# Expert-retrieval block: double-buffered key-score loads, bf16 one-hot tiles and a three-part bf16 split of the gates

A Trainium2 kernel in raw Bass, reviewed for correctness before it was run.

## The reference

~~~python
import jax, jax.numpy as jnp
from jax import lax
import numpy as np
D_MODEL = 1024
BATCH = 1
SEQ = 512
DEPTH = 1
HGRN_HEADS = 4
HGRN_HEAD_DIM = 128
HGRN_WIDTH = HGRN_HEADS * HGRN_HEAD_DIM
HGRN_CHUNK = 64
FOX_HEADS = 8
FOX_HEAD_DIM = 64
FOX_WIDTH = FOX_HEADS * FOX_HEAD_DIM
FOX_QBLOCK = 128
PEER_HEADS = 8
PEER_DK = 256
PEER_DK_HALF = PEER_DK // 2
N_KEYS = 128
N_EXPERTS = N_KEYS * N_KEYS
PEER_TOPK = 16
PEER_CHUNK = 128
RMS_EPS = 1e-6
_IN_SIZES = (HGRN_WIDTH, HGRN_WIDTH, HGRN_WIDTH, HGRN_WIDTH,
             FOX_WIDTH, FOX_WIDTH, FOX_WIDTH, FOX_HEADS,
             D_MODEL, D_MODEL)
IN_WIDTH = sum(_IN_SIZES)
IN_SPLITS = tuple(int(v) for v in np.cumsum(_IN_SIZES)[:-1])
kernel_name = "hgrn2_fox_gated_peer_block"
def rms_norm(x, w):
    xf = x.astype(jnp.float32)
    y = xf * lax.rsqrt(jnp.mean(xf * xf, axis=-1, keepdims=True) + RMS_EPS)
    return (y * w.astype(jnp.float32)).astype(x.dtype)
def hgrn2_mixer(q, f_logit, i, g, lb, norm_w):
    B, S, _ = q.shape
    C, H, dh = HGRN_CHUNK, HGRN_HEADS, HGRN_HEAD_DIM
    n_chunks = S // C
    f32 = jnp.float32
    qf = jax.nn.silu(q.astype(f32))
    f = lb + (1.0 - lb) * jax.nn.sigmoid(f_logit.astype(f32))
    log_f = jnp.log(f)
    k = 1.0 - f
    def to_chunks(t):
        return t.reshape(B, n_chunks, C, H, dh).transpose(1, 0, 3, 2, 4)
    qc, kc, vc, lfc = to_chunks(qf), to_chunks(k), to_chunks(i.astype(f32)), to_chunks(log_f)
    causal = jnp.tril(jnp.ones((C, C), dtype=bool))
    def step(state, inp):
        qb, kb, vb, lfb = inp
        cum = jnp.cumsum(lfb, axis=-2)
        diff = cum[..., :, None, :] - cum[..., None, :, :]
        decay = jnp.exp(jnp.where(causal[:, :, None], diff, -jnp.inf))
        scores = jnp.einsum('bhtk,bhsk,bhtsk->bhts', qb, kb, decay)
        o = jnp.einsum('bhts,bhsv->bhtv', scores, vb) \
            + jnp.einsum('bhtk,bhkv->bhtv', qb * jnp.exp(cum), state)
        last = cum[..., -1:, :]
        new_state = jnp.exp(last[..., 0, :])[..., None] * state \
            + jnp.einsum('bhsk,bhsv->bhkv', kb * jnp.exp(last - cum), vb)
        return new_state, o
    s0 = jnp.zeros((B, H, dh, dh), f32)
    _, o = lax.scan(step, s0, (qc, kc, vc, lfc))
    o = o.transpose(1, 0, 3, 2, 4).reshape(B, S, H, dh)
    o = o * lax.rsqrt(jnp.mean(o * o, axis=-1, keepdims=True) + RMS_EPS)
    o = o * norm_w.astype(f32).reshape(H, dh)
    o = o.reshape(B, S, HGRN_WIDTH) * jax.nn.silu(g.astype(f32))
    return o.astype(q.dtype)
def fox_attention(q, k, v, f_logit, f_bias):
    B, S, _ = q.shape
    H, dh, QB = FOX_HEADS, FOX_HEAD_DIM, FOX_QBLOCK
    nb = S // QB
    log_f = jax.nn.log_sigmoid(f_logit.astype(jnp.float32) + f_bias.astype(jnp.float32))
    c = jnp.cumsum(log_f, axis=1).transpose(0, 2, 1)
    scale = dh ** -0.5
    qh = q.reshape(B, S, H, dh).transpose(0, 2, 1, 3) * scale
    kh = k.reshape(B, S, H, dh).transpose(0, 2, 1, 3)
    vh = v.reshape(B, S, H, dh).transpose(0, 2, 1, 3)
    q_blocks = qh.reshape(B, H, nb, QB, dh).transpose(2, 0, 1, 3, 4)
    cq_blocks = c.reshape(B, H, nb, QB).transpose(2, 0, 1, 3)
    key_pos = jnp.arange(S)
    def block(args):
        qb, cqb, bi = args
        s = jnp.einsum('bhqd,bhkd->bhqk', qb, kh).astype(jnp.float32)
        s = s + cqb[..., :, None] - c[..., None, :]
        q_pos = bi * QB + jnp.arange(QB)
        mask = key_pos[None, :] <= q_pos[:, None]
        p = jax.nn.softmax(jnp.where(mask, s, -jnp.inf), axis=-1)
        return jnp.einsum('bhqk,bhkd->bhqd', p.astype(vh.dtype), vh)
    o = lax.map(block, (q_blocks, cq_blocks, jnp.arange(nb)))
    return o.transpose(1, 0, 3, 2, 4).reshape(B, S, FOX_WIDTH)
def peer_ffn(x, w_q, sub_keys, u_table, v_table):
    B, S, D = x.shape
    T = B * S
    xt = x.reshape(T, D)
    q = (xt @ w_q).reshape(T, PEER_HEADS, 2, PEER_DK_HALF)
    s = jnp.einsum('thpd,hpnd->thpn', q, sub_keys).astype(jnp.float32)
    s1, i1 = lax.top_k(s[:, :, 0], PEER_TOPK)
    s2, i2 = lax.top_k(s[:, :, 1], PEER_TOPK)
    cand = (s1[..., :, None] + s2[..., None, :]).reshape(T, PEER_HEADS, PEER_TOPK * PEER_TOPK)
    cand_idx = (i1[..., :, None] * N_KEYS + i2[..., None, :]).reshape(T, PEER_HEADS, PEER_TOPK * PEER_TOPK)
    top_s, pos = lax.top_k(cand, PEER_TOPK)
    idx = jnp.take_along_axis(cand_idx, pos, axis=-1)
    gates = jax.nn.softmax(top_s, axis=-1).astype(x.dtype)
    nc = T // PEER_CHUNK
    HK = PEER_HEADS * PEER_TOPK
    def chunk(args):
        xc, ic, gc = args
        u = u_table[ic]
        a = jax.nn.gelu(jnp.einsum('cd,ced->ce', xc, u), approximate=False) * gc
        return jnp.einsum('ce,ced->cd', a, v_table[ic])
    out = lax.map(chunk, (xt.reshape(nc, PEER_CHUNK, D),
                          idx.reshape(nc, PEER_CHUNK, HK),
                          gates.reshape(nc, PEER_CHUNK, HK)))
    return out.reshape(B, S, D)
def setup_inputs(seed: int = 0) -> dict:
    key = jax.random.key(seed)
    ks = jax.random.split(key, 16)
    f32 = jnp.float32
    nrm = lambda k, shape, s: jax.random.normal(k, shape, f32) * s
    return {
        "x": nrm(ks[0], (BATCH, SEQ, D_MODEL), 1.0),
        "norm_mix_w": 1.0 + nrm(ks[1], (DEPTH, D_MODEL), 0.02),
        "w_in": nrm(ks[2], (DEPTH, D_MODEL, IN_WIDTH), D_MODEL ** -0.5),
        "hgrn_lb_logits": nrm(ks[3], (DEPTH + 1, HGRN_WIDTH), 0.5),
        "hgrn_norm_w": 1.0 + nrm(ks[4], (DEPTH, HGRN_WIDTH), 0.02),
        "fox_f_bias": 2.0 + nrm(ks[5], (DEPTH, FOX_HEADS), 0.5),
        "w_branch_hgrn": nrm(ks[6], (DEPTH, HGRN_WIDTH, D_MODEL), HGRN_WIDTH ** -0.5),
        "w_branch_fox": nrm(ks[7], (DEPTH, FOX_WIDTH, D_MODEL), FOX_WIDTH ** -0.5),
        "w_out": nrm(ks[8], (DEPTH, D_MODEL, D_MODEL), D_MODEL ** -0.5),
        "norm_ffn_w": 1.0 + nrm(ks[9], (DEPTH, D_MODEL), 0.02),
        "peer_w_q": nrm(ks[10], (DEPTH, D_MODEL, PEER_HEADS * PEER_DK), D_MODEL ** -0.5),
        "peer_sub_keys": nrm(ks[11], (DEPTH, PEER_HEADS, 2, N_KEYS, PEER_DK_HALF), PEER_DK_HALF ** -0.5),
        "peer_u": nrm(ks[12], (DEPTH, N_EXPERTS, D_MODEL), D_MODEL ** -0.5),
        "peer_v": nrm(ks[13], (DEPTH, N_EXPERTS, D_MODEL), 0.5),
        "norm_final_w": 1.0 + nrm(ks[14], (D_MODEL,), 0.02),
    }
def reference(x, norm_mix_w, w_in, hgrn_lb_logits, hgrn_norm_w, fox_f_bias, w_branch_hgrn,
              w_branch_fox, w_out, norm_ffn_w, peer_w_q, peer_sub_keys, peer_u, peer_v,
              norm_final_w):
    lb_all = jnp.cumsum(jax.nn.softmax(hgrn_lb_logits.astype(jnp.float32), axis=0), axis=0)
    h = x
    for l in range(DEPTH):
        xn = rms_norm(h, norm_mix_w[l])
        proj = xn @ w_in[l]
        hq, hf, hi, hg, fq, fk, fv, ff, ga, gb = jnp.split(proj, IN_SPLITS, axis=-1)
        a = hgrn2_mixer(hq, hf, hi, hg, lb_all[l], hgrn_norm_w[l])
        b = fox_attention(fq, fk, fv, ff, fox_f_bias[l])
        merged = jax.nn.sigmoid(ga) * (a @ w_branch_hgrn[l]) \
            + jax.nn.sigmoid(gb) * (b @ w_branch_fox[l])
        h = h + merged @ w_out[l]
        h = h + peer_ffn(rms_norm(h, norm_ffn_w[l]), peer_w_q[l], peer_sub_keys[l],
                         peer_u[l], peer_v[l])
    return rms_norm(h, norm_final_w)
_drawn_inputs = setup_inputs
def setup_inputs(seed=0):
    import zlib
    import numpy as np
    out = dict(_drawn_inputs(seed))
    spreads = {}
    factors = {'hgrn_norm_w': 3.012, 'norm_final_w': 2.874}
    for name, (base, spread) in spreads.items():
        noise = np.random.default_rng([zlib.crc32(name.encode()), seed]).standard_normal(out[name].shape)
        drawn = base * np.exp(spread * noise) if base else spread * noise
        out[name] = __import__('jax').numpy.asarray(drawn.astype(out[name].dtype))
    for name, factor in factors.items():
        out[name] = (out[name] * factor).astype(out[name].dtype)
    return out
~~~

## The kernel before

This version passed the check below.

Parts that the change does not touch are left out, as marked.

~~~python
import concourse.bass as bass
from concourse import mybir
from contextlib import ExitStack
F32 = mybir.dt.float32
F32R = mybir.dt.float32r
BF16 = mybir.dt.bfloat16
U32 = mybir.dt.uint32
ALU = mybir.AluOpType
ACT = mybir.ActivationFunctionType
AX = mybir.AxisListType
P = 128
D = 1024
T = 512
KD = D // P
NT = T // P
HH, HF = 4, 8
DHF = 64
PH = 8
NK = 128
NC = NK
TOPK = 16
EPS = 1e-6
W = KD * P
LOWEST = -3.0e38
RAW, SPL = 4, 8
LEAD = 4
LOAD_LEAD = 7
COL_HF = [512 + P * i for i in range(4)]
COL_HQ = [P * i for i in range(4)]
COL_HI = [1024 + P * i for i in range(4)]
COL_FV = [3072 + P * i for i in range(4)]
COL_FF = [3584]
COL_FQ = [2048 + P * i for i in range(4)]
COL_FK = [2560 + P * i for i in range(4)]
COL_GATES = [3592 + P * i for i in range(16)]
COL_HG = [1536 + P * i for i in range(4)]
COLS = COL_HF + COL_HQ + COL_HI + COL_FV + COL_FF + COL_FQ + COL_FK + COL_GATES + COL_HG
N_IN = len(COLS)
HF0, HQ0, HI0, FV0, FF0, FQ0, FK0, GA0, HG0 = 0, 4, 8, 12, 16, 17, 21, 25, 41
BR0 = N_IN
WO0 = BR0 + KD
WQ0 = WO0 + KD
NQ = PH * 2
U0 = WQ0 + NQ
V0 = U0 + NC
N_UNITS = V0 + NC
LEVELS = 7
EV_DIAG, EV_OFFX, EV_OFFY, EV_OUT, EV = 7, 8, 9, 10, 11
HG_STEP0 = 12
FX_STEP0 = 26
PT_OFF = [0, 512, 896, 1152]
PT_LEN = [512, 384, 256, 128]
P_OFF = [0, 128, 384, 768]
TB = 32
QUAD = 4
TILE_LINKS = 59
def exp_events(e):
    return (e // EV) * 8 + min(e % EV, 7) + (1 if e % EV > EV_OFFX else 0)
def hgrn_slots(n):
    lo = 2 * (n - HG_STEP0)
    return [e for e in (lo, lo + 1) if 0 <= e < EV * HH]
def exp_slot(e):
    return ((e // EV) * LEVELS + e % EV) % 3
def build(nc, xT, w_in, norm_mix, lb_logits, hgrn_norm, fox_bias, w_a, w_b, w_out, norm_ffn, w_q, keys,
          u_t, v_tab, norm_final, c_f32, c_mask, c_iota, yT):
    gates_d = nc.dram_tensor("gates_raw", (16, P, T), F32, kind="Internal").ap()
    scores_d = nc.dram_tensor("key_scores", (NT, P, NQ, NK), F32, kind="Internal").ap()
    gelu_d = nc.dram_tensor("gelu_ux", (NC, P, T), F32, kind="Internal").ap()
    dense_d = nc.dram_tensor("dense_gates", (T // TB, P, NC * TB), F32, kind="Internal").ap()
    outer = ExitStack()
    def sb(ctx, name, shape, dt=F32):
        return ctx.enter_context(nc.sbuf_tensor(name, shape, dt))
    def sem(name):
        return outer.enter_context(nc.semaphore(name))
    with outer:
# ... lines 76 to 82 left out
        bank = [outer.enter_context(nc.psum_tensor(f"bank{i}", [P, T], F32)) for i in range(8)]
# ... lines 84 to 99 left out
        def load_unit(sp, n):
# ... lines 101 to 110 left out
            elif n < U0:
                sp.dma_start(raw[:, s, :].rearrange("p (k c) -> p k c", k=KD), unit_source(n)) \
                    .then_inc(unit_loaded[s], 16)
            else:
                sp.dma_start(raw[:, s, :], unit_source(n)).then_inc(unit_loaded[s], 16)
        def loads_before(n, s):
            return sum(2 if BR0 <= m < WO0 else 1 for m in range(s, n + 1, RAW))
        def last_step(n):
            return n | 3 if HI0 <= n < FF0 else n
        def split_hi(eng, n, group=None):
            s = n % RAW
            extra = 0 if group is None else group * (16 // RAW)
            more = 0 if group is None else group
            eng.wait_ge(unit_loaded[s], extra + 16 * loads_before(n, s))
            if n >= SPL:
                eng.wait_ge(unit_used, more + last_step(n - SPL) + 1)
            eng.activation(spl[:, 0, n % SPL, :], raw[:, s, :], ACT.Copy).then_inc(hi_done, 1)
        def split_lo(eng, n, group=None):
            more = 0 if group is None else group
            eng.wait_ge(hi_done, more + n + 1)
            eng.tensor_tensor(spl[:, 1, n % SPL, :], raw[:, n % RAW, :],
                              spl[:, 0, n % SPL, :].bitcast(F32), ALU.subtract).then_inc(lo_done, 1)
        def passes(out, w_hi, w_lo, x_hi, x_lo, first, last):
            nc.tensor.matmul(out, w_hi, x_hi, start=first, stop=False)
# ... lines 135 to 144 left out
        ctx = ExitStack()
        with ctx:
            kc = sb(ctx, "kc", [P, 8, T])
            late = sb(ctx, "late", [P, KD, T])
            fk = sb(ctx, "fk", [P, 4, T])
            lev = sb(ctx, "lev", [P, 3, T])
            s_diag = sb(ctx, "s_diag", [P, NT, P])
            s_off = sb(ctx, "s_off", [P, 6, P])
            off_q = sb(ctx, "off_q", [P, 4, P])
# ... lines 154 to 233 left out
            def act_fox_exp(act_e, h):
                for i in (3, 2, 1, 0):
                    act_e.wait_ge(fx_max, 4 * h + (4 - i if i > 1 else 4))
                    if h >= 1 and i == 3:
                        act_e.wait_ge(fx_tr, 4 * h)
# ... lines 239 to 241 left out
            def fox_scores(i):
                if i == 3:
                    return bank[4][:, :]
                if i == 2:
                    return bank[5][:, 0:384]
                return bank[6][:, 0:256] if i == 1 else bank[6][:, 256:384]
            def fox_tr_bank(j):
                return bank[[7, 4, 5, 6][j]][:, 0:PT_LEN[j]]
            def hgrn_exp(act_e, e):
# ... lines 251 to 257 left out
                elif l == EV_OFFX:
                    if h == 0:
                        act_e.wait_ge(f_scan, HH)
                    if h >= 1:
                        act_e.wait_ge(hg_mm, EV * (h - 1) + EV_OFFY + 1)
                    c = cum[:, h, :].rearrange("p (i x) -> p i x", i=NT)
                    act_e.activation(off_q[:, 0:2, :], c[:, 1:3, :], ACT.Exp)
                    act_e.activation(off_q[:, 3, :], c[:, 3, :], ACT.Exp)
# ... lines 266 to 270 left out
            def _(act_e):
# ... lines 272 to 284 left out
                for n in range(N_IN):
# ... lines 286 to 308 left out
                    elif n < HG0:
# ... lines 310 to 312 left out
                        act_e.activation(spill[:, g % 2, :], pr[:, :], ACT.Copy).then_inc(proj_out[n % 2], 1)
                    else:
                        if n - HG0 >= 2:
                            act_e.wait_ge(proj_out[n % 2], n // 2)
# ... lines 317 to 327 left out
                    if 0 <= h < 2 * HF:
                        if h % 2 == 0:
                            act_fox_exp(act_e, h // 2)
                        else:
                            for j in range(4):
                                act_e.wait_ge(fx_tr, 4 * (h // 2) + j + 1)
# ... lines 334 to 346 left out
            def _(dve):
# ... lines 348 to 357 left out
                link(dve.tensor_tensor(lbt[:, 2, :], lbt[:, 0, :], lbt[:, 4, :], ALU.subtract))
                dve.tensor_tensor(lbt[:, 3, :], lbt[:, 1, :], lbt[:, 4, :], ALU.subtract).then_inc(lb_diff, 1)
                dve.wait_ge(mean_mm, 1)
                dve.tensor_scalar(lev[:, 0, :], bank[4][:, :], 1.0 / D, EPS, ALU.mult, ALU.add) \
# ... lines 362 to 364 left out
                for k in range(KD):
# ... lines 366 to 368 left out
                    if k >= 1:
                        dve.wait_ge(xn_hi, k)
                        dve.tensor_tensor(act[:, 1, k - 1, :], late[:, k - 1, :],
                                          act[:, 0, k - 1, :].bitcast(F32), ALU.subtract).then_inc(xn_lo, 1)
                dve.wait_ge(xn_hi, KD)
                dve.tensor_tensor(act[:, 1, KD - 1, :], late[:, KD - 1, :],
                                  act[:, 0, KD - 1, :].bitcast(F32), ALU.subtract).then_inc(xn_lo, 1)
                dve.wait_ge(lb_exp, 1)
                link(dve.tensor_tensor(lbt[:, 5, :], lbt[:, 2, :], lbt[:, 3, :], ALU.add))
# ... lines 378 to 381 left out
                def pre1(e):
# ... lines 383 to 389 left out
                    dve.tensor_tensor(o[:, :, 1, :], c[:, :, 1, :], mid, ALU.subtract)
                    dve.tensor_tensor(o[:, :, 0, :], mid, c[:, :, 0, :], ALU.subtract).then_inc(hg_diff, 1)
                def pre2(e):
                    if e >= EV * HH:
# ... lines 394 to 525 left out
            def _(pe):
# ... lines 527 to 597 left out
                def fox_transposes(h):
                    if h >= 1:
                        pe.wait_ge(fx_out, h)
                    pe.wait_ge(fx_norm, 4 * (h + 1))
                    for j in range(NT):
                        for i in range(j, NT):
                            ins = nc.tensor.transpose(fox_tr_bank(j)[:, (i - j) * P:(i - j + 1) * P],
                                                      probs[:, P_OFF[i] + j * P:P_OFF[i] + (j + 1) * P], ident)
                        ins.then_inc(fx_tr, 1)
                def fox_pv(h):
                    pe.wait_ge(fx_trout, 4 * (h + 1))
                    for j in range(NT):
                        ins = nc.tensor.matmul(bank[7][0:DHF, j * P:T], fv[:, j, h * DHF:(h + 1) * DHF],
                                               probs_t[:, PT_OFF[j]:PT_OFF[j] + PT_LEN[j]],
                                               start=j == 0, stop=j == NT - 1)
                    ins.then_inc(fx_pv, 1)
                for n in range(N_IN):
# ... lines 615 to 634 left out
        ctx = ExitStack()
        with ctx:
            abs_ = sb(ctx, "ab_split", [P, 2, KD, T], F32R)
            gate = sb(ctx, "gate", [P, 2, 2, T])
# ... lines 639 to 642 left out
            nb = sb(ctx, "nb", [P, 2, T])
            key_t = sb(ctx, "key_t", [P, NQ, NK])
            qt = sb(ctx, "qt", [P, 2, T])
            scs = sb(ctx, "scs", [P, 2, NT, NK])
            keys_in = sem("keys_in")
            ab_hi, ab_lo = sem("ab_hi"), sem("ab_lo")
# ... lines 649 to 659 left out
            def store_scores(sp, j):
                sp.wait_ge(sc_out, j + 1)
                sp.dma_start(scores_d[:, :, j, :].rearrange("i p k -> p i k"), scs[:, j % 2, :, :]) \
                    .then_inc(sc_stored[j % 2], 16)
            @block.sync
# ... lines 665 to 697 left out
            def _(act_e):
                for k in range(KD):
                    act_e.activation(abs_[:, 0, k, :], ab[:, k, :], ACT.Copy).then_inc(ab_hi, 1)
                for n in range(BR0, U0):
# ... lines 702 to 709 left out
                    elif n < WQ0:
# ... lines 711 to 715 left out
                        if c == KD - 1:
                            act_e.wait_ge(h_mean, 1)
                            act_e.activation(nb[:, 1, :], nb[:, 0, :], ACT.Sqrt).then_inc(h_root, 1)
                            for k in range(KD):
                                act_e.wait_ge(x2_ready, k + 1)
                                act_e.activation(act[:, 0, k, :], mbuf[:, k % 2, :], ACT.Copy) \
                                    .then_inc(x2_hi, 1)
                    else:
                        j = n - WQ0
                        act_e.wait_ge(unit_used, n + 1)
# ... lines 726 to 729 left out
            def _(dve):
                for k in range(KD):
                    dve.wait_ge(ab_hi, k + 1)
                    dve.tensor_tensor(abs_[:, 1, k, :], ab[:, k, :], abs_[:, 0, k, :].bitcast(F32),
                                      ALU.subtract).then_inc(ab_lo, 1)
                for c in range(KD):
                    dve.wait_ge(sg_ready, c + 1)
# ... lines 737 to 745 left out
                    dve.tensor_tensor(act[:, 1, c, :], mbuf[:, c % 2, :], act[:, 0, c, :].bitcast(F32),
                                      ALU.subtract).then_inc(m_lo, 1)
                for c in range(KD):
                    dve.wait_ge(xres_in[c % 2], 16 * (c // 2 + 1))
# ... lines 750 to 757 left out
                def x2_rest(k):
                    dve.wait_ge(x2_hi, k + 1)
                    dve.tensor_tensor(act[:, 1, k, :], mbuf[:, k % 2, :], act[:, 0, k, :].bitcast(F32),
                                      ALU.subtract).then_inc(x2_lo, 1)
                for k in range(KD):
                    if k >= 2:
# ... lines 764 to 769 left out
                for j in range(NQ):
# ... lines 771 to 773 left out
                    dve.tensor_copy(scs[:, j % 2, :, :],
                                    bank[2 + j % 2][:, :].rearrange("p (i k) -> p i k", i=NT)) \
                        .then_inc(sc_out, 1)
            @block.tensor
            def _(pe):
# ... lines 779 to 805 left out
                def key_scores(j):
# ... lines 807 to 809 left out
                    if j >= 2:
                        pe.wait_ge(sc_out, j - 1)
                    for i in range(NT):
                        c = slice(i * P, (i + 1) * P)
                        ins = nc.tensor.matmul(bank[2 + j % 2][:, c], qt[:, j % 2, c], key_t[:, j, :],
                                               start=True, stop=True)
                    ins.then_inc(sc_mm, 1)
                for j in range(NQ):
                    n = WQ0 + j
                    pe.wait_ge(lo_done, n + 1)
                    if j >= 2:
                        pe.wait_ge(qt_ready, j - 1)
                    unit_product(bank[j % 2][:, :], n, act, (pe, x2_lo) if j == 0 else None).then_inc(unit_used, 1)
                    if j >= 1:
                        key_scores(j - 1)
                key_scores(NQ - 1)
        mixbuf = sb(outer, "mixbuf", [P, 2 * NC * TB])
        stage = mixbuf[:, :].rearrange("p (s c t) -> p s c t", s=2, c=NC)
        gates_in = mixbuf[:, 0:8 * T].rearrange("p (s b c t) -> p s b c t", s=2, c=4, t=TB)
        gelu_in = mixbuf[:, 8 * T:16 * T].rearrange("p (s c t) -> p s c t", s=2, c=4)
        mix_in = [sem("mix_in0"), sem("mix_in1")]
        def mix(sp, half, part_no):
            sp.dma_start(gates_in[:, half, :, :, :].rearrange("p b c t -> p b (c t)"),
                         dense_d[:, :, bass.ds(part_no * (4 * TB), 4 * TB)].rearrange("b p x -> p b x")) \
                .then_inc(mix_in[half], 16)
            sp.dma_start(gelu_in[:, half, :, :],
                         gelu_d[bass.ds(part_no * 4, 4), :, :].rearrange("c p t -> p c t")) \
                .then_inc(mix_in[half], 16)
        ctx = ExitStack()
        with ctx:
            gl = sb(ctx, "gl", [P, 4, T])
            knock = sb(ctx, "knock", [P, 4 * NK])
            cand = sb(ctx, "cand", [P, 2, TOPK, TOPK])
            top_v = sb(ctx, "top_v", [P, 2, 2, TOPK])
            top_i = sb(ctx, "top_i", [P, 2, 2, TOPK], U32)
            pair_v = sb(ctx, "pair_v", [P, PH, TOPK])
            pair_i = sb(ctx, "pair_i", [P, 2, TOPK], U32)
            rank = sb(ctx, "rank", [P, 2, 2, TOPK], U32)
            rank_f = sb(ctx, "rank_f", [P, 2, 2, TOPK])
            key_f = sb(ctx, "key_f", [P, 2, 2, TOPK])
            pick = sb(ctx, "pick", [P, 4, TOPK, TOPK])
            slot = sb(ctx, "slot", [P, 3, PH, TOPK])
            gsum = sb(ctx, "gsum", [P, 2, PH])
            slot_t = sb(ctx, "slot_t", [P, 4, T])
            blk = sb(ctx, "blk", [P, 4, 2 * TB])
            ghi = sb(ctx, "ghi", [P, P], F32R)
            gfull = sb(ctx, "gfull", [P, P])
            iota_f = sb(ctx, "iota_f", [P, P])
            hot1 = sb(ctx, "hot1", [P, 2, QUAD, NK], F32R)
            hot2 = sb(ctx, "hot2", [P, QUAD, NK])
            hotg = sb(ctx, "hotg", [P, 2, 2, QUAD, NK], F32R)
            scb = hotg[:, :, :, :, :].rearrange("p s g t k -> p (s g t k)").bitcast(F32) \
                .rearrange("p (h s k) -> p h s k", h=PH, s=2)
            iota_in, sc_loaded = sem("iota_in"), sem("sc_loaded")
            heads_read = sem("heads_read")
            z_free = sem("z_free")
            gelu_stored = [sem(f"gelu_stored{i}") for i in range(4)]
            tk_shift, tk_exp, tk_slots, tk_tr = sem("tk_shift"), sem("tk_exp"), sem("tk_slots"), sem("tk_tr")
            tchain, bchain = sem("tchain"), sem("bchain")
            hot_ready, hotg_ready = sem("hot_ready"), sem("hotg_ready")
            quad_done = sem("quad_done")
            quad_out = sem("quad_out")
            stage_stored = [sem("stage_stored0"), sem("stage_stored1")]
            TILE_CHUNKS = 12
            PAIR_CHUNKS = 2 * TILE_CHUNKS
            GATE_BODIES = T // (2 * TB)
            QB = 2 * TB // QUAD
            BLOCK_CHUNKS = 8
            block = ctx.enter_context(nc.Block())
            @block.sync
            def _(sp):
                def load_u(n, group):
                    sp.wait_ge(lo_done, group + n - RAW + 1)
                    sp.dma_start(raw[:, n % RAW, :], u_t[group + (n - U0), :, :]).then_inc(unit_loaded[n % RAW], 16)
                sp.dma_start(iota_f[:, :], c_iota).then_inc(iota_in, 16)
                early = (2 * PAIR_CHUNKS + GATE_BODIES * BLOCK_CHUNKS) // 8
                with sp.Fori(0, early) as g:
                    for j in range(8):
                        load_u(U0 + LOAD_LEAD + j, g * 8)
                for half in range(2):
                    sp.wait_ge(stage_stored[half], 16 * (GATE_BODIES + 1))
                for slot_no in range(4):
                    sp.wait_ge(gelu_stored[slot_no], 16 * 3)
                mix(sp, 0, 0)
                mix(sp, 1, 1)
                for n in range(U0 + LOAD_LEAD + 8 * early, V0 + LOAD_LEAD):
                    load_unit(sp, n)
            @block.gpsimd
            def _(pool):
                with pool.Fori(0, NC // 8) as g:
                    for j in range(8):
                        split_lo(pool, U0 + LEAD + j, g * 8)
            @block.scalar
            def _(act_e):
                act_e.sem_inc(z_free, 2)
                act_e.sem_inc(quad_out, 4)
                for s in gelu_stored + stage_stored:
                    act_e.sem_inc(s, 16)
                def chunk(j, group):
                    n = U0 + j
                    split_hi(act_e, n + LEAD, group)
                    act_e.wait_ge(unit_used, group + n + 1)
                    act_e.wait_ge(gelu_stored[j % 4], group * 4 + 16 * (j // 4 + 1))
                    act_e.activation(gl[:, j % 4, :], bank[j % 2][:, :], ACT.Gelu).then_inc(z_free, 1)
                    act_e.wait_ge(z_free, group + j + 3)
                    act_e.dma_start(gelu_d[group + j, :, :], gl[:, j % 4, :]).then_inc(gelu_stored[j % 4], 16)
                with act_e.Fori(0, 2) as pair:
                    for s in range(2):
                        tile = pair * 2 + s
                        act_e.wait_ge(heads_read, tile + 1)
                        act_e.dma_start(scb[:, :, :, :].rearrange("p h s k -> p (h s) k"),
                                        scores_d[tile, :, :, :]).then_inc(sc_loaded, 16)
                        for j in range(TILE_CHUNKS):
                            chunk(s * TILE_CHUNKS + j, pair * PAIR_CHUNKS)
                            if j == TILE_CHUNKS - 2:
                                act_e.wait_ge(tk_shift, tile + 1)
                                act_e.activation(slot[:, 2, :, :], slot[:, 2, :, :], ACT.Exp).then_inc(tk_exp, 1)
                base = 2 * PAIR_CHUNKS
                with act_e.Fori(0, GATE_BODIES) as b:
                    for j in range(BLOCK_CHUNKS):
                        chunk(base + j, b * BLOCK_CHUNKS)
                        for q in (2 * j, 2 * j + 1):
                            half, at = q // (QB // 2), q % (QB // 2) * QUAD
                            act_e.wait_ge(quad_done, b * QB + q + 3)
                            if at == 0:
                                act_e.wait_ge(stage_stored[half], b * 16 + 16)
                            act_e.activation(stage[:, half, :, at:at + QUAD],
                                             bank[4 + q % 4][:, :].rearrange("p (t c) -> p c t", t=QUAD),
                                             ACT.Copy).then_inc(quad_out, 1)
                        if j % 4 == 3:
                            half = j // 4
                            act_e.wait_ge(quad_out, b * QB + 4 + (half + 1) * (QB // 2))
                            act_e.dma_start(dense_d[b * 2 + half, :, :],
                                            stage[:, half, :, :].rearrange("p c t -> p (c t)")) \
                                .then_inc(stage_stored[half], 16)
                base += GATE_BODIES * BLOCK_CHUNKS
                for j in range(NC - base):
                    chunk(base + j, 0)
                for s in range(4):
                    act_e.wait_ge(gelu_stored[s], 16 * (NC // 4 + 1))
                for s in range(2):
                    act_e.wait_ge(stage_stored[s], 16 * (GATE_BODIES + 1))
            @block.vector
            def _(dve):
                dve.sem_inc(heads_read, 1)
                dve.wait_ge(iota_in, 16)
                ranks = iota_f[:, 0:TOPK].unsqueeze(1).unsqueeze(1).to_broadcast([P, 4, TOPK, TOPK])
                with dve.Fori(0, NT) as tile:
                    count = [0]
                    def link(ins, hold=False):
                        count[0] += 1
                        ins.then_inc(tchain, 1)
                        dve.wait_ge(tchain, tile * TILE_LINKS + count[0])
                        if hold:
                            dve.nop(nofuse=True)
                    def top16(lists, n):
                        rest = [knock[:, m * n:(m + 1) * n] for m in range(len(lists))]
                        for values, index, src in lists:
                            ins = dve.max(values[:, 0:8], src)
                        link(ins, hold=True)
                        for values, index, src in lists:
                            dve.max_index(index[:, 0:8], values[:, 0:8], src)
                        for (values, index, src), left in zip(lists, rest):
                            ins = dve.match_replace(left, values[:, 0:8], src, LOWEST)
                        link(ins, hold=True)
                        for (values, index, src), left in zip(lists, rest):
                            ins = dve.max(values[:, 8:16], left)
                        link(ins, hold=True)
                        for (values, index, src), left in zip(lists, rest):
                            ins = dve.max_index(index[:, 8:16], values[:, 8:16], left)
                        link(ins, hold=True)
                    dve.wait_ge(sc_loaded, (tile + 1) * 16)
                    dve.nop(nofuse=True)
                    for h in range(0, PH, 2):
                        top16([(top_v[:, a, s, :], top_i[:, a, s, :], scb[:, h + a, s, :])
                               for a in range(2) for s in range(2)], NK)
                        dve.tensor_copy(key_f[:, :, :, :], top_i[:, :, :, :])
                        link(dve.tensor_tensor(cand[:, :, :, :],
                                               top_v[:, :, 0, :].unsqueeze(3).to_broadcast([P, 2, TOPK, TOPK]),
                                               top_v[:, :, 1, :].unsqueeze(2).to_broadcast([P, 2, TOPK, TOPK]),
                                               ALU.add), hold=True)
                        top16([(pair_v[:, h + a, :], pair_i[:, a, :],
                                cand[:, a, :, :].rearrange("p a b -> p (a b)")) for a in range(2)], TOPK * TOPK)
                        dve.tensor_scalar(rank[:, :, 0, :], pair_i[:, :, :], 4, None, ALU.logical_shift_right)
                        link(dve.tensor_scalar(rank[:, :, 1, :], pair_i[:, :, :], TOPK - 1, None, ALU.bitwise_and))
                        link(dve.tensor_copy(rank_f[:, :, :, :], rank[:, :, :, :]))
                        link(dve.tensor_tensor(pick[:, :, :, :],
                                               rank_f[:, :, :, :].rearrange("p a s k -> p (a s) k")
                                               .unsqueeze(3).to_broadcast([P, 4, TOPK, TOPK]),
                                               ranks, ALU.is_equal))
                        link(dve.tensor_tensor(pick[:, :, :, :], pick[:, :, :, :],
                                               key_f[:, :, :, :].rearrange("p a s k -> p (a s) k")
                                               .unsqueeze(2).to_broadcast([P, 4, TOPK, TOPK]), ALU.mult))
                        for a in range(2):
                            ins = dve.tensor_reduce(slot[:, 0:2, h + a, :], pick[:, 2 * a:2 * a + 2, :, :],
                                                    AX.X, ALU.add)
                        if h < PH - 2:
                            link(ins, hold=True)
                    ins.then_inc(heads_read, 1)
                    dve.wait_ge(heads_read, tile + 2)
                    dve.tensor_tensor(slot[:, 2, :, :], pair_v[:, :, :],
                                      pair_v[:, :, 0:1].to_broadcast([P, PH, TOPK]), ALU.subtract) \
                        .then_inc(tk_shift, 1)
                    dve.wait_ge(tk_exp, tile + 1)
                    link(dve.tensor_reduce(gsum[:, 0, :], slot[:, 2, :, :], AX.X, ALU.add))
                    link(dve.reciprocal(gsum[:, 1, :], gsum[:, 0, :]))
                    dve.tensor_tensor(slot[:, 2, :, :], slot[:, 2, :, :],
                                      gsum[:, 1, :].unsqueeze(2).to_broadcast([P, PH, TOPK]), ALU.mult) \
                        .then_inc(tk_slots, 1)
                    dve.wait_ge(tk_tr, tile + 1)
                    tr = bank[2]
                    cols = bass.ds(tile * P, P)
                    dve.tensor_copy(slot_t[:, 0:2, cols], tr[:, 0:2 * P].rearrange("p (a t) -> p a t", a=2))
                    dve.tensor_copy(gfull[:, :], tr[:, 2 * P:3 * P])
                    link(dve.tensor_copy(ghi[:, :], tr[:, 2 * P:3 * P]))
                    dve.tensor_copy(slot_t[:, 2, cols], ghi[:, :].bitcast(F32))
                    link(dve.tensor_tensor(slot_t[:, 3, cols], gfull[:, :], ghi[:, :].bitcast(F32), ALU.subtract))
                    assert count[0] == TILE_LINKS, count[0]
                with dve.Fori(0, GATE_BODIES) as b:
                    dve.tensor_copy(blk[:, :, :], slot_t[:, :, bass.ds(b * (2 * TB), 2 * TB)]) \
                        .then_inc(bchain, 1)
                    dve.wait_ge(bchain, b + 1)
                    for q in range(QB):
                        dve.wait_ge(quad_done, b * QB + q + 1)
                        cols = slice(q * QUAD, (q + 1) * QUAD)
                        iota = iota_f[:, :].unsqueeze(1).to_broadcast([P, QUAD, P])
                        dve.tensor_tensor(hot1[:, q % 2, :, :], iota,
                                          blk[:, 0, cols].unsqueeze(2).to_broadcast([P, QUAD, P]), ALU.is_equal)
                        dve.tensor_tensor(hot2[:, :, :], iota,
                                          blk[:, 1, cols].unsqueeze(2).to_broadcast([P, QUAD, P]),
                                          ALU.is_equal).then_inc(hot_ready, 1)
                        dve.wait_ge(hot_ready, b * QB + q + 1)
                        dve.tensor_tensor(hotg[:, q % 2, :, :, :],
                                          hot2[:, :, :].unsqueeze(1).to_broadcast([P, 2, QUAD, P]),
                                          blk[:, 2:4, cols].unsqueeze(3).to_broadcast([P, 2, QUAD, P]),
                                          ALU.mult).then_inc(hotg_ready, 1)
                        dve.wait_ge(hotg_ready, b * QB + q + 1)
            @block.tensor
            def _(pe):
                pe.sem_inc(quad_done, 2)
                def chunk(j, group):
                    n = U0 + j
                    pe.wait_ge(lo_done, group + n + 1)
                    pe.wait_ge(z_free, group + j + 1)
                    unit_product(bank[j % 2][:, :], n, act).then_inc(unit_used, 1)
                with pe.Fori(0, 2) as pair:
                    for s in range(2):
                        for j in range(TILE_CHUNKS):
                            chunk(s * TILE_CHUNKS + j, pair * PAIR_CHUNKS)
                        pe.wait_ge(tk_slots, pair * 2 + s + 1)
                        for a in range(3):
                            ins = nc.tensor.transpose(bank[2][:, a * P:(a + 1) * P],
                                                      slot[:, a, :, :].rearrange("p h k -> p (h k)"), ident)
                        ins.then_inc(tk_tr, 1)
                base = 2 * PAIR_CHUNKS
                with pe.Fori(0, GATE_BODIES) as b:
                    for j in range(BLOCK_CHUNKS):
                        chunk(base + j, b * BLOCK_CHUNKS)
                        for q in (2 * j, 2 * j + 1):
                            pe.wait_ge(hotg_ready, b * QB + q + 1)
                            pe.wait_ge(quad_out, b * QB + q + 1)
                            for t in range(QUAD):
                                for g in range(2):
                                    ins = nc.tensor.matmul(bank[4 + q % 4][:, t * P:(t + 1) * P],
                                                           hot1[:, q % 2, t, :], hotg[:, q % 2, g, t, :],
                                                           start=g == 0, stop=g == 1)
                            ins.then_inc(quad_done, 1)
                base += GATE_BODIES * BLOCK_CHUNKS
                for j in range(NC - base):
                    chunk(base + j, 0)
        ctx = ExitStack()
        with ctx:
            aw = sb(ctx, "aw", [P, 2, T])
            aws = sb(ctx, "aws", [P, 2, 4, T], F32R)
            fsq = sb(ctx, "fsq", [P, 2, T])
            fnb = sb(ctx, "fnb", [P, 2, T])
            a_mult, a_hi, a_lo = sem("a_mult"), sem("a_hi"), sem("a_lo")
            bank_final = sem("bank_final")
            f_h, f_sq, f_ms, f_mean, f_root, f_inv, f_out, stored = (
                sem("f_h"), sem("f_sq"), sem("f_ms"), sem("f_mean"), sem("f_root"), sem("f_inv"),
                sem("f_out"), sem("stored"))
            BODY = 8
            BODIES = NC // BODY
            block = ctx.enter_context(nc.Block())
            @block.sync
            def _(sp):
                def body(g, units):
                    for half in range(2):
# ... lines 1098 to 1103 left out
                        if units == BODY:
                            sp.wait_ge(a_mult, g * BODY + 4 * half + 4)
                            mix(sp, half, g * 2 + half + 2)
                with sp.Fori(0, BODIES - 1) as g:
                    body(g, BODY)
                body(BODIES - 1, BODY - LOAD_LEAD)
# ... lines 1110 to 1114 left out
            def _(pool):
                with pool.Fori(0, BODIES - 1) as g:
                    for j in range(BODY):
                        split_lo(pool, V0 + LEAD + j, g * BODY)
# ... lines 1119 to 1121 left out
            def _(act_e):
                def body(g, units):
                    for j in range(BODY):
# ... lines 1125 to 1128 left out
                        act_e.activation(aws[:, 0, j % 4, :], aw[:, j % 2, :], ACT.Copy).then_inc(a_hi, 1)
                with act_e.Fori(0, BODIES - 1) as g:
                    body(g, BODY)
                body(BODIES - 1, BODY - LEAD)
# ... lines 1133 to 1140 left out
            def _(dve):
                def body(g):
                    for j in range(BODY):
                        half = j // 4
                        if j % 4 == 0:
                            dve.wait_ge(mix_in[half], g * 32 + 32)
                        dve.tensor_tensor(aw[:, j % 2, :].rearrange("p (b t) -> p b t", t=TB),
                                          gelu_in[:, half, j % 4, :].rearrange("p (b t) -> p b t", t=TB),
                                          gates_in[:, half, :, j % 4, :], ALU.mult).then_inc(a_mult, 1)
                        dve.wait_ge(a_hi, g * BODY + j + 1)
                        dve.tensor_tensor(aws[:, 1, j % 4, :], aw[:, j % 2, :],
                                          aws[:, 0, j % 4, :].bitcast(F32), ALU.subtract).then_inc(a_lo, 1)
                        dve.wait_ge(a_lo, g * BODY + j + 1)
                with dve.Fori(0, BODIES) as g:
                    body(g)
                for c in range(KD):
# ... lines 1157 to 1167 left out
            def _(pe):
# ... lines 1169 to 1183 left out
                body(0, True, False)
                with pe.Fori(1, BODIES - 1) as g:
                    body(g, False, False)
                body(BODIES - 1, False, True)
# ... lines 1188 to 1191 left out
def kernel(x, norm_mix_w, w_in, hgrn_lb_logits, hgrn_norm_w, fox_f_bias, w_branch_hgrn, w_branch_fox,
           w_out, norm_ffn_w, peer_w_q, peer_sub_keys, peer_u, peer_v, norm_final_w):
    import numpy as np
    import concourse.bacc as bacc
    from concourse.bass_utils import run_bass_kernel_spmd
    c = np.ascontiguousarray
# ... lines 1198 to 1209 left out
    arrays = {
# ... lines 1211 to 1220 left out
        "w_q": c(peer_w_q[0]),
        "keys": c(peer_sub_keys[0].reshape(NQ, NK, P).transpose(2, 0, 1)),
        "u_t": c(peer_u[0].reshape(NK, NC, KD, P).transpose(1, 3, 2, 0).reshape(NC, P, W)),
        "v_tab": c(peer_v[0].reshape(NK, NC, D)),
        "norm_final": c(norm_final_w.reshape(KD, P).T),
        "c_f32": c_f32.astype(np.float32),
# ... lines 1227 to 1230 left out
    args = {n: nc.dram_tensor("in_" + n, a.shape, mybir.dt.from_np(a.dtype), kind="ExternalInput").ap()
            for n, a in arrays.items()}
    y = nc.dram_tensor("out_yT", (D, T), F32, kind="ExternalOutput").ap()
# ... lines 1234 to 1237 left out
~~~

## The change

The change loads the next tile's key scores while the current tile is being ranked. It uses two `scb` halves, a first load issued from the sync engine, and later loads issued part-way through a tile's chunks. It also moves the dense-gate construction to bf16: both one-hot sets come from a single comparison against an interleaved iota. The fp32 gates are split into three bf16 parts, which three accumulating matmuls add back to about 24 bits. The one-hot buffers reuse the score memory once retrieval is over.

~~~diff
--- before.py
+++ after.py
@@ -52,9 +52,10 @@
 PT_LEN = [512, 384, 256, 128]
 P_OFF = [0, 128, 384, 768]
 TB = 32
 QUAD = 4
-TILE_LINKS = 59
+PARTS = 3
+TILE_LINKS = 61
 def exp_events(e):
     return (e // EV) * 8 + min(e % EV, 7) + (1 if e % EV > EV_OFFX else 0)
 def hgrn_slots(n):
     lo = 2 * (n - HG_STEP0)
@@ -849,19 +850,21 @@
             key_f = sb(ctx, "key_f", [P, 2, 2, TOPK])
             pick = sb(ctx, "pick", [P, 4, TOPK, TOPK])
             slot = sb(ctx, "slot", [P, 3, PH, TOPK])
             gsum = sb(ctx, "gsum", [P, 2, PH])
-            slot_t = sb(ctx, "slot_t", [P, 4, T])
-            blk = sb(ctx, "blk", [P, 4, 2 * TB])
-            ghi = sb(ctx, "ghi", [P, P], F32R)
-            gfull = sb(ctx, "gfull", [P, P])
+            slot_t = sb(ctx, "slot_t", [P, 2 + PARTS, T], BF16)
+            blk = sb(ctx, "blk", [P, 2 + PARTS, 2 * TB], BF16)
+            remain = sb(ctx, "remain", [P, P])
             iota_f = sb(ctx, "iota_f", [P, P])
-            hot1 = sb(ctx, "hot1", [P, 2, QUAD, NK], F32R)
-            hot2 = sb(ctx, "hot2", [P, QUAD, NK])
-            hotg = sb(ctx, "hotg", [P, 2, 2, QUAD, NK], F32R)
-            scb = hotg[:, :, :, :, :].rearrange("p s g t k -> p (s g t k)").bitcast(F32) \
-                .rearrange("p (h s k) -> p h s k", h=PH, s=2)
-            iota_in, sc_loaded = sem("iota_in"), sem("sc_loaded")
+            iota_q = sb(ctx, "iota_q", [P, NK, QUAD], BF16)
+            scb = sb(ctx, "scb", [P, 2, PH, 2, NK])
+            hots = scb[:, :, :, :, :].rearrange("p b h s k -> p (b h s k)").bitcast(BF16)
+            size = NK * QUAD
+            hot = hots[:, 0:4 * size].rearrange("p (b s k t) -> p b s k t", b=2, s=2, t=QUAD)
+            hotg = hots[:, 4 * size:(4 + 2 * PARTS) * size] \
+                .rearrange("p (b g k t) -> p b g k t", b=2, g=PARTS, t=QUAD)
+            iota_in = sem("iota_in")
+            sc_loaded = [sem("sc_loaded0"), sem("sc_loaded1")]
             heads_read = sem("heads_read")
             z_free = sem("z_free")
             gelu_stored = [sem(f"gelu_stored{i}") for i in range(4)]
             tk_shift, tk_exp, tk_slots, tk_tr = sem("tk_shift"), sem("tk_exp"), sem("tk_slots"), sem("tk_tr")
@@ -880,8 +883,10 @@
             def _(sp):
                 def load_u(n, group):
                     sp.wait_ge(lo_done, group + n - RAW + 1)
                     sp.dma_start(raw[:, n % RAW, :], u_t[group + (n - U0), :, :]).then_inc(unit_loaded[n % RAW], 16)
+                sp.dma_start(scb[:, 0, :, :, :].rearrange("p h s k -> p (h s) k"), scores_d[0, :, :, :]) \
+                    .then_inc(sc_loaded[0], 16)
                 sp.dma_start(iota_f[:, :], c_iota).then_inc(iota_in, 16)
                 early = (2 * PAIR_CHUNKS + GATE_BODIES * BLOCK_CHUNKS) // 8
                 with sp.Fori(0, early) as g:
                     for j in range(8):
@@ -915,13 +920,15 @@
                     act_e.dma_start(gelu_d[group + j, :, :], gl[:, j % 4, :]).then_inc(gelu_stored[j % 4], 16)
                 with act_e.Fori(0, 2) as pair:
                     for s in range(2):
                         tile = pair * 2 + s
-                        act_e.wait_ge(heads_read, tile + 1)
-                        act_e.dma_start(scb[:, :, :, :].rearrange("p h s k -> p (h s) k"),
-                                        scores_d[tile, :, :, :]).then_inc(sc_loaded, 16)
                         for j in range(TILE_CHUNKS):
                             chunk(s * TILE_CHUNKS + j, pair * PAIR_CHUNKS)
+                            if j == TILE_CHUNKS // 3:
+                                act_e.wait_ge(heads_read, tile + 1)
+                                following = tile + 1 if s == 0 else pair * -2 + 2
+                                act_e.dma_start(scb[:, 1 - s, :, :, :].rearrange("p h s k -> p (h s) k"),
+                                                scores_d[following, :, :, :]).then_inc(sc_loaded[1 - s], 16)
                             if j == TILE_CHUNKS - 2:
                                 act_e.wait_ge(tk_shift, tile + 1)
                                 act_e.activation(slot[:, 2, :, :], slot[:, 2, :, :], ACT.Exp).then_inc(tk_exp, 1)
                 base = 2 * PAIR_CHUNKS
@@ -953,9 +960,12 @@
             def _(dve):
                 dve.sem_inc(heads_read, 1)
                 dve.wait_ge(iota_in, 16)
                 ranks = iota_f[:, 0:TOPK].unsqueeze(1).unsqueeze(1).to_broadcast([P, 4, TOPK, TOPK])
-                with dve.Fori(0, NT) as tile:
+                dve.tensor_copy(iota_q[:, :, :], iota_f[:, :].unsqueeze(2).to_broadcast([P, NK, QUAD])) \
+                    .then_inc(iota_in, 1)
+                def retrieve_tile(pair, s):
+                    tile = pair * 2 + s
                     count = [0]
                     def link(ins, hold=False):
                         count[0] += 1
                         ins.then_inc(tchain, 1)
@@ -977,13 +987,13 @@
                         link(ins, hold=True)
                         for (values, index, src), left in zip(lists, rest):
                             ins = dve.max_index(index[:, 8:16], values[:, 8:16], left)
                         link(ins, hold=True)
-                    dve.wait_ge(sc_loaded, (tile + 1) * 16)
+                    dve.wait_ge(sc_loaded[s], pair * 16 + 16)
                     dve.nop(nofuse=True)
                     for h in range(0, PH, 2):
-                        top16([(top_v[:, a, s, :], top_i[:, a, s, :], scb[:, h + a, s, :])
-                               for a in range(2) for s in range(2)], NK)
+                        top16([(top_v[:, a, side, :], top_i[:, a, side, :],
+                                scb[:, s, h + a, side, :]) for a in range(2) for side in range(2)], NK)
                         dve.tensor_copy(key_f[:, :, :, :], top_i[:, :, :, :])
                         link(dve.tensor_tensor(cand[:, :, :, :],
                                                top_v[:, :, 0, :].unsqueeze(3).to_broadcast([P, 2, TOPK, TOPK]),
                                                top_v[:, :, 1, :].unsqueeze(2).to_broadcast([P, 2, TOPK, TOPK]),
@@ -1019,30 +1029,34 @@
                     dve.wait_ge(tk_tr, tile + 1)
                     tr = bank[2]
                     cols = bass.ds(tile * P, P)
                     dve.tensor_copy(slot_t[:, 0:2, cols], tr[:, 0:2 * P].rearrange("p (a t) -> p a t", a=2))
-                    dve.tensor_copy(gfull[:, :], tr[:, 2 * P:3 * P])
-                    link(dve.tensor_copy(ghi[:, :], tr[:, 2 * P:3 * P]))
-                    dve.tensor_copy(slot_t[:, 2, cols], ghi[:, :].bitcast(F32))
-                    link(dve.tensor_tensor(slot_t[:, 3, cols], gfull[:, :], ghi[:, :].bitcast(F32), ALU.subtract))
+                    link(dve.tensor_copy(slot_t[:, 2, cols], tr[:, 2 * P:3 * P]))
+                    link(dve.tensor_tensor(remain[:, :], tr[:, 2 * P:3 * P], slot_t[:, 2, cols], ALU.subtract))
+                    link(dve.tensor_copy(slot_t[:, 3, cols], remain[:, :]))
+                    link(dve.tensor_tensor(slot_t[:, 4, cols], remain[:, :], slot_t[:, 3, cols], ALU.subtract))
                     assert count[0] == TILE_LINKS, count[0]
+                with dve.Fori(0, NT // 2) as pair:
+                    for s in range(2):
+                        retrieve_tile(pair, s)
+                dve.wait_ge(iota_in, 17)
+                dve.wait_ge(sc_loaded[0], 16 * (NT // 2 + 1))
                 with dve.Fori(0, GATE_BODIES) as b:
                     dve.tensor_copy(blk[:, :, :], slot_t[:, :, bass.ds(b * (2 * TB), 2 * TB)]) \
                         .then_inc(bchain, 1)
                     dve.wait_ge(bchain, b + 1)
                     for q in range(QB):
                         dve.wait_ge(quad_done, b * QB + q + 1)
                         cols = slice(q * QUAD, (q + 1) * QUAD)
-                        iota = iota_f[:, :].unsqueeze(1).to_broadcast([P, QUAD, P])
-                        dve.tensor_tensor(hot1[:, q % 2, :, :], iota,
-                                          blk[:, 0, cols].unsqueeze(2).to_broadcast([P, QUAD, P]), ALU.is_equal)
-                        dve.tensor_tensor(hot2[:, :, :], iota,
-                                          blk[:, 1, cols].unsqueeze(2).to_broadcast([P, QUAD, P]),
+                        dve.tensor_tensor(hot[:, q % 2, :, :, :],
+                                          iota_q[:, :, :].unsqueeze(1).to_broadcast([P, 2, NK, QUAD]),
+                                          blk[:, 0:2, cols].unsqueeze(2).to_broadcast([P, 2, NK, QUAD]),
                                           ALU.is_equal).then_inc(hot_ready, 1)
                         dve.wait_ge(hot_ready, b * QB + q + 1)
                         dve.tensor_tensor(hotg[:, q % 2, :, :, :],
-                                          hot2[:, :, :].unsqueeze(1).to_broadcast([P, 2, QUAD, P]),
-                                          blk[:, 2:4, cols].unsqueeze(3).to_broadcast([P, 2, QUAD, P]),
+                                          hot[:, q % 2, 1, :, :].unsqueeze(1).to_broadcast([P, PARTS, NK, QUAD]),
+                                          blk[:, 2:2 + PARTS, cols].unsqueeze(2)
+                                          .to_broadcast([P, PARTS, NK, QUAD]),
                                           ALU.mult).then_inc(hotg_ready, 1)
                         dve.wait_ge(hotg_ready, b * QB + q + 1)
             @block.tensor
             def _(pe):
@@ -1068,12 +1082,12 @@
                         for q in (2 * j, 2 * j + 1):
                             pe.wait_ge(hotg_ready, b * QB + q + 1)
                             pe.wait_ge(quad_out, b * QB + q + 1)
                             for t in range(QUAD):
-                                for g in range(2):
+                                for g in range(PARTS):
                                     ins = nc.tensor.matmul(bank[4 + q % 4][:, t * P:(t + 1) * P],
-                                                           hot1[:, q % 2, t, :], hotg[:, q % 2, g, t, :],
-                                                           start=g == 0, stop=g == 1)
+                                                           hot[:, q % 2, 0, :, t], hotg[:, q % 2, g, :, t],
+                                                           start=g == 0, stop=g == PARTS - 1)
                             ins.then_inc(quad_done, 1)
                 base += GATE_BODIES * BLOCK_CHUNKS
                 for j in range(NC - base):
                     chunk(base + j, 0)
~~~

## The check

The check is the build for the chip, then a run in the instruction-level simulator with its race detector on. The run must end, and the outputs must be finite and agree with the reference within bounds. The ways it can end:

A. it passes
B. a data race: two accesses to the same memory (SBUF, PSUM or DRAM) that nothing orders, a PSUM bank conflict among them
C. a semaphore race: a wait that different increments can meet, or an increment or clear that is not ordered with a wait and can change what the wait sees
D. deadlock or hang: instructions wait on each other for ever, whether the build finds the cycle, the simulator stops, or the run times out
E. NaN or inf turns up in an output or on the way
F. wrong values: finite, but they differ from the reference by more than the check allows
G. a read of memory that was never written or still holds another tile's data, or an access out of bounds
H. the build refuses the kernel: no space, an operand or instruction that the hardware rules do not allow, or a check of the builder such as low-precision accumulation
I. the chip stops the program with an error

## The review, before the run

**Score buffers `scb` (highest risk).** SP loads tile 0 into half 0. ACT then loads `following` into half `1 - s` after `act_e.wait_ge(heads_read, tile + 1)`.

| tile | wait on `heads_read` | source → half | semaphore after |
|---|---|---|---|
| 0 | 1 (DVE's initial increment) | 1 → 1 | `sc_loaded[1]` = 16 |
| 1 | 2 (tile 0 read) | 2 → 0 | `sc_loaded[0]` = 32 |
| 2 | 3 (tile 1 read) | 3 → 1 | `sc_loaded[1]` = 32 |
| 3 | 4 (tile 2 read) | 0 → 0 (unused) | `sc_loaded[0]` = 48 |

Each refill waits for the tile that last read that half. DVE waits `pair * 16 + 16` on `sc_loaded[s]`, which gives 16, 16, 32, 32 and matches the table.

Each later increment of one semaphore is issued only after DVE has passed the earlier wait, through `heads_read`. Partial completions of two DMAs therefore cannot mix, even though SP and ACT both feed `sc_loaded[0]`.

**Aliasing of `hot` and `hotg` on `scb`.** `size` is 512. `hot` takes bf16 elements 0–2047 and `hotg` 2048–5119, out of 8192. They cover half 0 and part of half 1. Half 0's last load is closed by `dve.wait_ge(sc_loaded[0], 16 * (NT // 2 + 1))`, which is 48. Half 1's last load was awaited by tile 3. DVE's own reads of `scb` end before the tile's later `tchain` waits. Safe.

**One-hot reuse against PE.** Both tiles are indexed by `q % 2`. DVE waits `quad_done >= b*QB+q+1` with a seed of 2, so quad q-2 has finished. PE waits `hotg_ready`, which follows the `hot_ready` wait. Safe.

**`iota_q` and `iota_in`.** The DVE increment follows its own wait for 16, and 17 needs both sources. Values 0–127 are exact in bf16.

**`tchain`.** Four head pairs give 13 links each, plus three trailing ones, 55 in all. Two softmax links and four split links make 61, equal to `TILE_LINKS`. Every read-after-write in the split (`slot_t[2]`, `remain`, `slot_t[3]`, `slot_t[4]`) has a link between. The last read of `bank[2]` is linked before the next `tk_slots`, so PE cannot overwrite it early.

**Deadlock.** ACT's `heads_read` wait at j = 4 concerns the previous tile. That tile's head reads had to finish before ACT passed `tk_shift` at j = 10. The score load for tile t+1 does not depend on tile t's retrieval. No cycle.

**Shapes.** `hot` resolves k to 2048/16 = 128, and `hotg` to 3072/24 = 128. Comparison and multiply use three free dimensions, as the old `hotg` operation did. `hot[..., 0, :, t]` is key 1 as the stationary operand, and `hotg` carries key 2, as before. The three matmuls start at g = 0 and stop at g = 2, and the column groups in a bank run one after another.

**PSUM operands.** `remain` reads one PSUM tensor and one SBUF tensor. The Trainium skill's PSUM page allows a VectorE instruction at most one PSUM tensor input.

**Numerics.** Key indices are exact in bf16. A one-hot times a bf16 part is exact, and three parts hold about 24 bits. PSUM sums in fp32, so precision is not reduced.

**Space.** The touched buffers go from 24576 to 23680 bytes per partition.

**Least trusted.** The builder-facing forms new to the shown code deserve the least trust. They include the negative register expression `pair * -2 + 2`, the size-changing `.bitcast(BF16)`, the fp32/bf16 `tensor_tensor`, and two register-offset operands in one instruction. The expression itself evaluates to 2 and 0, both in range. The rearranged view is contiguous, so the bitcast is well defined. Nothing shown forbids any of them.

Chances: A 74%, B 4%, C 3%, D 2%, E 1%, F 4%, G 3%, H 8%, I 1%.

Forecast: A

## The result

The version passed the check.

## Why

The version passed, so no fault has to be explained. What follows is what keeps each risky place safe, from the printed lines.

**Refilling a score half.** ACT issues the load into half `1 - s` only after `act_e.wait_ge(heads_read, tile + 1)`. DVE seeds `heads_read` with 1 and adds 1 per tile, so before loading during tile t, tiles 0 to t-1 have been read. The half being refilled last held tile t-1. From tile 1 on, ACT's `tk_shift` wait in tile t-1 already gives the same order, since DVE raises `tk_shift` after its own wait for `heads_read`, so this wait is a second guard.

**Counting the loads.** Half 0 receives tile 0 from SP, tile 2 during tile 1, and an unused copy of tile 0 during tile 3. Half 1 receives tiles 1 and 3. DVE waits `dve.wait_ge(sc_loaded[s], pair * 16 + 16)`, so both halves are asked for 16, then 32. Each later load of a half is issued only after DVE has finished the head reads of the tile that consumed the load before it. Increments of two loads therefore never mix on one semaphore.

**One-hot tiles over the score memory.** `hot` takes bf16 elements 0 to 2047 and `hotg` 2048 to 5119. A half of `scb` is 4096 bf16 elements, so the two tiles cover all of half 0 and the first 1024 elements of half 1. The unused third load of half 0 is the danger. `dve.wait_ge(sc_loaded[0], 16 * (NT // 2 + 1))` waits for 48, which includes it. Waiting for 32 would not include that load.

**Reuse of the one-hot pair.** DVE writes slot `q % 2` after `quad_done` reaches `b * QB + q + 1`. With PE's seed of 2 this means quad q-2 is finished.

**Accumulating three parts.** Four column groups share one bank, and each opens with `start=g == 0`. The Trainium skill, "PSUM — Partial Sum Buffer", says that an opening matmul clears the written-bits of the whole bank in the quadrants it touches. This is harmless because `for g in range(PARTS)` is the inner loop, so each group closes before the next opens. With `g` outside `t`, the later openings would clear the first groups' bits. Their second parts would then overwrite instead of add.

**The split.** Each step reads what the previous one wrote, and a `link` stands between them. Three bf16 parts carry about 24 bits, and multiplying them by 0 or 1 loses nothing. The indices 0 to 127 are exact in bf16. Dropping the third part would leave about 16 bits of each gate; that variant was not run.

**Chain count.** A tile has 4 × 13 + 3 + 2 + 4 = 61 links, equal to `TILE_LINKS`. The kernel's own code checks this while it is built, with `assert count[0] == TILE_LINKS, count[0]`.

**Build.** The pass shows that the register expression `pair * -2 + 2`, the bitcast view and the mixed fp32/bf16 operands are accepted.

**Not settled.** The result gives no error margin and no timing, so neither the gain in speed nor the distance to the bound is known. No variant with a wait removed was run. Lines left out above, among them the end of the block that stores `scores_d`, are covered only by the pass as a whole.

## On a chip

Nothing shown ran on a chip, so whether the earlier score loads and the bf16 tiles save time there is open. The code also now reads both matmul operands with a step of four bf16 elements (`hot[:, q % 2, 0, :, t]`, `hotg[:, q % 2, g, :, t]`), and the cost of that step on the chip is not measured in anything shown.

## The review in hindsight

The forecast was right, and counting decided it. The table of `heads_read` waits against loads showed that each half is refilled only after its reader has finished. The value 48 in the wait before the gate loop then closed the overlap of the unused load with the one-hot tiles. The link count of 61 and the byte totals of 24576 and 23680 also hold when recounted.

One place was passed over quickly. The review says that "the column groups in a bank run one after another" without saying why that matters. The reason is that an opening matmul clears the written-bits over the whole bank, so the order of the `t` and `g` loops carries the correctness of the sum.

The 8% left for a build refusal rested on operand forms that the printed text alone could not confirm. The pass settles them.

## What to carry to other kernels

When a load is moved ahead into a second half, tabulate for every trip which load fills which half, which reader must have finished, and the semaphore value after it, including any surplus load on the last trip. When buffers are laid over memory that such loads fill, check that a wait covers the surplus load too. When several accumulation groups share a PSUM bank and quadrant and each opens with `start`, check that each one closes before the next opens, since an opening matmul clears the written-bits of the whole bank in its quadrants.
